# A change to a kernel

A Trainium2 kernel in raw Bass. Each change is traced through the code before it is run; then its result is given, and at the end why.

## The inputs

From the reference program:

~~~python
D_MODEL = 2048
BATCH = 1
SEQ = 256
DEPTH = 1
CHUNK = 64
EPS = 1e-6
GLA_HEADS = 4
GLA_DK = 128
GLA_DV = 256
GLA_GATE_RANK = 16
GLA_GATE_TAU = 16.0
GDN_HEADS = 8
GDN_DK = 128
GDN_DV = 128
GDN_CONV = 4
MIX_WIDTH = GLA_HEADS * GLA_DV + GDN_HEADS * GDN_DV
GLA_QK = GLA_HEADS * GLA_DK
GLA_V = GLA_HEADS * GLA_DV
GDN_QK = GDN_HEADS * GDN_DK
GDN_V = GDN_HEADS * GDN_DV
SPLIT_SIZES = (GLA_QK, GLA_QK, GLA_V, GLA_GATE_RANK, GLA_V,
               GDN_QK, GDN_QK, GDN_V, GDN_HEADS, GDN_HEADS, GDN_V)
IN_COLS = sum(SPLIT_SIZES)
D_FF = ((8 * D_MODEL // 3 + 255) // 256) * 256
kernel_name = "hybrid_gla_gated_deltanet_block"
_drawn_inputs = setup_inputs
def setup_inputs(seed: int = 0) -> dict:
    key = jax.random.key(seed)
    ks = jax.random.split(key, 20)
    f32 = jnp.float32
    def nrm(k, shape, scale):
        return jax.random.normal(k, shape, f32) * scale
    def gain(k, n):
        return 1.0 + 0.02 * jax.random.normal(k, (n,), f32)
    dt = jnp.exp(jax.random.uniform(ks[9], (GDN_HEADS,), f32, np.log(1e-3), np.log(1e-1)))
    dt_bias = dt + jnp.log(-jnp.expm1(-dt))
    return {
        "x": jax.random.normal(ks[0], (BATCH, SEQ, D_MODEL), f32),
        "attn_norm_w": gain(ks[1], D_MODEL),
        "w_in": nrm(ks[2], (D_MODEL, IN_COLS), D_MODEL ** -0.5),
        "gla_gate_w2": nrm(ks[3], (GLA_GATE_RANK, GLA_QK), GLA_GATE_RANK ** -0.5),
        "gla_gate_b": nrm(ks[4], (GLA_QK,), 0.01),
        "gla_norm_w": gain(ks[5], GLA_DV),
        "gdn_conv_w": nrm(ks[6], (GDN_CONV, 2 * GDN_QK + GDN_V), GDN_CONV ** -0.5),
        "gdn_a_log": jnp.log(jax.random.uniform(ks[7], (GDN_HEADS,), f32, 1.0, 16.0)),
        "gdn_dt_bias": dt_bias,
        "gdn_norm_w": gain(ks[8], GDN_DV),
        "w_out": nrm(ks[10], (MIX_WIDTH, D_MODEL), MIX_WIDTH ** -0.5),
        "ffn_norm_w": gain(ks[11], D_MODEL),
        "w_gate": nrm(ks[12], (D_MODEL, D_FF), D_MODEL ** -0.5),
        "w_up": nrm(ks[13], (D_MODEL, D_FF), D_MODEL ** -0.5),
        "w_down": nrm(ks[14], (D_FF, D_MODEL), D_FF ** -0.5),
        "final_norm_w": gain(ks[15], D_MODEL),
    }
def setup_inputs(seed=0):
    import zlib
    import numpy as np
    out = dict(_drawn_inputs(seed))
    spreads = {}
    factors = {'gla_gate_b': 8.0,
     'gla_norm_w': 6.693,
     'gdn_norm_w': 7.032,
     'ffn_norm_w': 4.437,
     'final_norm_w': 2.746}
    for name, (base, spread) in spreads.items():
        noise = np.random.default_rng([zlib.crc32(name.encode()), seed]).standard_normal(out[name].shape)
        drawn = base * np.exp(spread * noise) if base else spread * noise
        out[name] = __import__('jax').numpy.asarray(drawn.astype(out[name].dtype))
    for name, factor in factors.items():
        out[name] = (out[name] * factor).astype(out[name].dtype)
    return out
~~~

## The kernel

This version passes the check below. Parts that the changes do not touch are left out, as marked.

~~~python
from contextlib import ExitStack
import concourse.bass as bass
from concourse import mybir
F32 = mybir.dt.float32
F32R = mybir.dt.float32r
ALU = mybir.AluOpType
ACT = mybir.ActivationFunctionType
AX_X = mybir.AxisListType.X
P = 128
T = 256
NB = T // P
D = 2048
KT = D // P
DFF = 5632
FT = DFF // P
EPS = 1e-6
DK = 128
GLA_HEADS, GDN_HEADS, RANK = 4, 8, 16
TAU = 16.0
TAPS = 4
BASE = 16
# ... lines 22 to 27 stand in the diff
UNIT = 1024
RING = 4
AHEAD = 2
PHASE_STEPS = 32
IN_BLOCKS = [c for p in range(4) for c in (B_K + COLS * p, B_Q + COLS * p, B_V + COLS * p, B_Z + COLS * p)]
IN_BLOCKS += [c for g in range(2) for c in (A_Q + COLS * g, A_K + COLS * g, A_V + 512 * g, A_V + 512 * g + COLS)]
IN_BLOCKS += [A_GATE + COLS * h for h in range(GLA_HEADS)]
NBLK = len(IN_BLOCKS)
BLK_UNITS = KT * COLS // UNIT
NARROW = BLK_UNITS
U_OUT = 1 + NBLK * BLK_UNITS
# ... lines 39 to 41 left out
GU_UNITS = 2 * BLK_UNITS
U_DOWN = U_GU + PAIRS * GU_UNITS
DOWN_UNITS = FT * 512 // UNIT
U_END = U_DOWN + 4 * DOWN_UNITS
def unit_of(ph, s):
    return 16 * ph + s // 2 + (0 if ph == 0 and s < 8 else 1)
def used_after(b):
    return BLK_UNITS if b == 0 else 1 + BLK_UNITS * (b + 1)
def evicted_after(b):
    return 1 if b == 0 else b + 2
# ... lines 52 to 58 stand in the diff
        def sb(name, words, dt=F32, stack=ctx):
            return stack.enter_context(nc.sbuf_tensor(name, [P, words], dt))
        def sem(name):
            return ctx.enter_context(nc.semaphore(name))
        def cut(t, at, *shape):
            n = 1
            for s in shape:
                n *= s
            v = t[:, at:at + n]
            if len(shape) == 2:
                return v.rearrange("p (a b) -> p a b", a=shape[0])
            if len(shape) == 3:
                return v.rearrange("p (a b c) -> p a b c", a=shape[0], b=shape[1])
            return v
# ... lines 73 to 77 left out
        big = sb("big", NB * D)
# ... lines 79 to 84 left out
        hhi, hlo = cut(hhi_t, 0, KT, T), cut(hlo_t, 0, KT, T)
        resid = cut(big, 0, NB, D)
# ... lines 87 to 93 left out
        mhi, mlo = cut(mhi_t, 0, KT, T), cut(mlo_t, 0, KT, T)
        consts = sb("consts", 8 * P, stack=mix_scope)
        mask = cut(consts, 0, 8, P)
        msum_t = sb("msum", 9 * P, F32R, mix_scope)
        msum = cut(msum_t, 0, 9, P)
        after, upto = msum[:, 0, :].bitcast(F32), msum[:, 8, :].bitcast(F32)
        kqv = cut(big, 0, 6, T)
        convd = cut(big, 6 * T, 6, T)
        sumsq = cut(big, 12 * T, 4, T)
        gkd = big[:, 0:2048].rearrange("p (b l t) -> p b l t", b=2, l=8)
        gqd = big[:, 2048:4096].rearrange("p (b l t) -> p b l t", b=2, l=8)
        work = sb("work", 2048, stack=mix_scope)
        convin = cut(work, 0, 6, T + TAPS - 1)
        gexp, gprod = cut(work, 0, 8, P), cut(work, 1024, 8, P)
        gdn_a = sb("gdn_a", 2048, stack=mix_scope)
        vtok, ktok = cut(gdn_a, 0, 4, P), cut(gdn_a, 512, 4, P)
        wup, ylow = cut(gdn_a, 1024, 4, P), cut(gdn_a, 1536, 4, P)
# ... lines 111 to 115 left out
        gam, bgam = cut(gdn_c, 0, 4, P), cut(gdn_c, 512, 4, P)
        attn, nmat, t1 = cut(gdn_c, 1024, 4, P), cut(gdn_c, 1536, 4, P), cut(gdn_c, 2048, 4, P)
# ... lines 118 to 120 left out
        stage = cut(gdn_c, 0, 2, 512)
        gdn_d = sb("gdn_d", 7 * 256 + 3 * 512, stack=mix_scope)
        z0, z1, z0d = cut(gdn_d, 0, 2, P), cut(gdn_d, 256, 2, P), cut(gdn_d, 512, 2, P)
        state, vnew = cut(gdn_d, 768, 2, P), cut(gdn_d, 1024, 2, P)
        qdec, ecum = cut(gdn_d, 1280, 2, P), cut(gdn_d, 1536, 2, P)
        gz, orms, omix = cut(gdn_d, 1792, 2, T), cut(gdn_d, 2304, 2, T), cut(gdn_d, 2816, 2, T)
# ... lines 127 to 132 left out
        gq, gk = cut(gq_t, 0, 2, 2, T), cut(gk_t, 0, 2, 2, T)
        gv = gv_t[:, :].rearrange("p (h b v) -> p h b v", h=4, b=2)
        loga_hi, loga_lo = cut(loga_hi_t, 0, NB, 512), cut(loga_lo_t, 0, NB, 512)
        loga = cut(gdn_d, 0, NB, 512)
        msum_in = cut(gdn_d, 1024, 9, P)
        tiny = sb("tiny", 12 * 16, stack=mix_scope)
        ab, gdec, beta, ecol, esuf = (cut(tiny, 32 * 0, 2, 16), cut(tiny, 32, 2, 8), cut(tiny, 48, 2, 8),
                                      cut(tiny, 64, 2, 8), cut(tiny, 80, 2, 8))
        base_t = sb("base", P + BASE, stack=mix_scope)
# ... lines 142 to 148 stand in the diff
        fhi_t = sb("ffhi", FT * T, F32R)
        flo_t = sb("fflo", FT * T, F32R)
        fhi, flo = cut(fhi_t, 0, FT, T), cut(flo_t, 0, FT, T)
        ffn_tmp = sb("ffn_tmp", 3 * 512)
        fgate, fup = ffn_tmp[:, 0:512], ffn_tmp[:, 512:1024]
        fprod = ffn_tmp[:, 1024:1536]
        final_w = sb("final_w", D)
        rb_col = [final_w[:, b * P:(b + 1) * P] for b in range(NB)]
        psd = [ctx.enter_context(nc.psum_tensor(f"psd{i}", [P, 512], F32)) for i in range(2)]
        psm = [ctx.enter_context(nc.psum_tensor(f"psm{i}", [P, 512], F32)) for i in range(6)]
        bank = psd + psm[4:6]
        raw_in = [sem(f"raw_in{i}") for i in range(RING)]
        hi_done, lo_done, unit_used = sem("hi_done"), sem("lo_done"), sem("unit_used")
        x_in = [sem(f"x_in{i}") for i in range(2 * NB)]
        vec_in_sem, gate_in, tiny_in = sem("vec_in"), sem("gate_in"), sem("tiny_in")
        pool_seq, pad_ready, cst_ready, msum_built, consts_ready = (sem("pool_seq"), sem("pad_ready"), sem("cst_ready"),
                                                                    sem("msum_built"), sem("consts_ready"))
        mask_ready = sem("mask_ready")
        ms_act, ms_dve, ms_total, ms_ln = sem("ms_act"), sem("ms_dve"), sem("ms_total"), sem("ms_ln")
        rstd_done, x_scaled0, x_scaled1 = sem("rstd_done"), sem("x_scaled0"), sem("x_scaled1")
        vec_ps, vec_done = sem("vec_ps"), sem("vec_done")
        hT_ps, hT_staged, hT_hi, hT_lo = sem("hT_ps"), sem("hT_staged"), sem("hT_hi"), sem("hT_lo")
        evicted = sem("evicted")
        ab_ps, logit_ps, ab_done, abs_done = sem("ab_ps"), sem("logit_ps"), sem("ab_done"), sem("abs_done")
        lnexp, loga_done, loga_split, gdec_step, act_tiny = sem("lnexp"), sem("loga_done"), sem("loga_split"), sem("gdec_step"), sem("act_tiny")
        cum_ps, cum_exp, tiny_done = sem("cum_ps"), sem("cum_exp"), sem("tiny_done")
        conv_step, silu_done, sq_done = sem("conv_step"), sem("silu_done"), sem("sq_done")
        nsum_ps, ln_done, rn_done, kq_normed = sem("nsum_ps"), sem("ln_done"), sem("rn_done"), sem("kq_normed")
        gu_done, decay_ps, cumb_ps, gam_done, ecum_done = (sem("gu_done"), sem("decay_ps"), sem("cumb_ps"),
                                                           sem("gam_done"), sem("ecum_done"))
# ... lines 179 to 186 stand in the diff
        ks_ps, vnew_done, z1_ps, z1_done = sem("ks_ps"), sem("vnew_done"), sem("z1_ps"), sem("z1_done")
        o_ps, osq_done, osum_ps, oln_done, orms_done, on_done = (sem("o_ps"), sem("osq_done"), sem("osum_ps"),
                                                                 sem("oln_done"), sem("orms_done"), sem("on_done"))
        omix_done, mix_hi, mix_lo = sem("omix_done"), sem("mix_hi"), sem("mix_lo")
        gsum_ps, gexp_done, gkd_done, gqd_done = sem("gsum_ps"), sem("gexp_done"), sem("gkd_done"), sem("gqd_done")
        score_ps, prod_done, gattn_done, cross_done = sem("score_ps"), sem("prod_done"), sem("gattn_done"), sem("cross_done")
        x_again, res_add, ssq_done, ss_done, r_ln, r_done = (sem("x_again"), sem("res_add"), sem("ssq_done"),
                                                             sem("ss_done"), sem("r_ln"), sem("r_done"))
        rcol_done, rb_ps, rb_done = sem("rcol_done"), sem("rb_ps"), sem("rb_done")
        g_scaled, g_silu, u_scaled, f_done, f_hi, f_lo = (sem("g_scaled"), sem("g_silu"), sem("u_scaled"),
                                                          sem("f_done"), sem("f_hi"), sem("f_lo"))
        fw_in, y_ready, stored = sem("fw_in"), sem("y_ready"), sem("stored")
# ... lines 199 to 205 left out
        def _(sp):
            def load(u, src, n=None):
                n = u if n is None else n
                sp.wait_ge(lo_done, n - RING + 1)
                sp.dma_start(ring(raw, u, src.shape[1]), src).then_inc(raw_in[slot(u)], 16)
            def rows(w, k0, nk, c0, nc_):
                return w[k0 * P:(k0 + nk) * P, bass.ds(c0, nc_)].rearrange("(k p) c -> p k c", p=P)
            for n in range(2 * NB):
                b, h = divmod(n, 2)
                at = slice(h * D // 2, (h + 1) * D // 2)
                sp.dma_start(resid[:, b, at], x_tok[:, b, at]).then_inc(x_in[n], 16)
            for u in range(RING):
                sp.dma_start(ring(raw, u, 4), rows(w_in, 4 * u, 4, IN_BLOCKS[0], COLS)).then_inc(raw_in[u], 16)
            sp.wait_ge(lo_done, 1)
            small = ring(raw, NARROW, KT)
            sp.dma_start(small[:, :, 0:RANK], rows(w_in, 0, KT, A_LR, RANK)).then_inc(raw_in[0], 16)
            sp.dma_start(small[:, :, 32:48], rows(w_in, 0, KT, B_A, 16)).then_inc(raw_in[0], 16)
# ... lines 223 to 238 stand in the diff
            for u in range(U_OUT, U_GU):
                c, q = divmod(u - U_OUT, OUT_UNITS)
                load(u, rows(w_out, OUT_ORDER[2 * q], 2, 512 * c, 512))
            with sp.Fori(0, PAIRS) as i:
                for q in range(GU_UNITS):
                    w = w_gate if q < BLK_UNITS else w_up
                    load(U_GU + q, rows(w, 4 * (q % BLK_UNITS), 4, i * COLS, COLS), i * GU_UNITS + (U_GU + q))
            sp.dma_start(final_w[:, :], final_norm_w.partition_broadcast(P)).then_inc(fw_in, 16)
            with sp.Fori(0, 2) as cc:
                for u in range(2 * DOWN_UNITS):
                    c, q = divmod(u, DOWN_UNITS)
                    load(U_DOWN + u, rows(w_down, 2 * q, 2, cc * 1024 + 512 * c, 512),
                         cc * (2 * DOWN_UNITS) + (U_DOWN + u))
            for n in range(4):
                sp.wait_ge(y_ready, n + 1)
                b, h = divmod(n, 2)
                sp.dma_start(out_tok[:, b, 1024 * h:1024 * (h + 1)],
                             resid[:, b, 1024 * h:1024 * (h + 1)]).then_inc(stored, 16)
            sp.wait_ge(stored, 64)
        @block.gpsimd
        def _(pool):
# ... lines 260 to 270 left out
            then(nc.gpsimd.memset(cst[:, 1:2], DK * EPS))
# ... lines 272 to 294 left out
            then(nc.gpsimd.memset(block_neg, -1.0))
            v = block_neg.rearrange("p (n c) -> p n c", c=BASE)
            keep(v, ALU.is_ge, 0, [[-BASE, BLOCKS], [0, BASE]], 1)
            keep(v, ALU.is_ge, BASE - 1, [[BASE, BLOCKS], [0, BASE]], -1)
            nc.gpsimd.memset(cst[:, 2:3], 1.0).then_inc(mask_ready, 1)
            def gla_q(n):
                head, b = divmod(n, 2)
                g, h = divmod(head, 2)
# ... lines 303 to 305 left out
                nc.gpsimd.tensor_tensor(gqd[:, b], gexp, gq[:, g, h:h + 1, b * P:(b + 1) * P].to_broadcast([P, 8, P]),
                                        ALU.mult).then_inc(gqd_done, 1)
            for p in range(4):
                pool.wait_ge(nmat_done, p + 1)
                for i in range(LEVELS):
                    n, lev = LEVELS * p + i, LOG_BASE + i
                    if n >= 2:
                        pool.wait_ge(t1_ps, n - 1)
                    nc.gpsimd.tensor_tensor(nmask[:, n % 2], nmat, mask[:, lev:lev + 1, :].to_broadcast([P, 4, P]),
                                            ALU.mult).then_inc(nmask_done, 1)
# ... lines 316 to 318 left out
        def _(act):
# ... lines 320 to 346 left out
            act.dma_start(alog_b, gdn_a_log.partition_broadcast(P)).then_inc(tiny_in, 16)
            act.dma_start(dtb_b, gdn_dt_bias.partition_broadcast(P)).then_inc(tiny_in, 16)
# ... lines 349 to 378 left out
            def evict(b):
# ... lines 380 to 384 left out
                elif b < 16 and b % 4 < 3:
                    p, j = divmod(b, 4)
# ... lines 387 to 393 left out
                elif b < 24:
                    g, j = divmod(b - 16, 4)
                    if j == 0:
                        copy(gq[:, g], two, scale=DK ** -0.5).then_inc(evicted, 1)
# ... lines 398 to 435 left out
            def out_norm(n, ps, sum_ps, width, dv, s, s0):
                if s == s0:
                    act.wait_ge(o_ps, n + 1)
                    if n:
                        act.wait_ge(on_done, n)
                    nc.scalar.activation(orms, ps, ACT.Square).then_inc(osq_done, 1)
                if s == s0 + 1:
                    act.wait_ge(osum_ps, n + 1)
                    o = orms.rearrange("p a t -> p (a t)")[:, 0:width]
                    rsqrt(o, sum_ps, o, 1.0 / dv, eps_c, oln_done, n + 1, orms_done)
            def gdn(p, s):
                n = p + 1
                if s == 1:
# ... lines 449 to 453 left out
                    rsqrt(sumsq[:, 2:4], psm[1][:, :].rearrange("p (h t) -> p h t", h=2), sumsq[:, 2:4], float(DK),
                          dk_eps_c, ln_done, 2 * p + 2, rn_done)
                if s == 2:
                    act.wait_ge(decay_ps, n)
                    act.wait_ge(cumb_ps, n)
                    nc.scalar.activation(gam, psm[4][:, :].rearrange("p (j t) -> p j t", j=4), ACT.Exp).then_inc(gam_done, 1)
                    nc.scalar.activation(ecum, psm[5][:, 0:T].rearrange("p (h t) -> p h t", h=2), ACT.Exp).then_inc(ecum_done, 1)
                if s == 3:
                    act.wait_ge(vT_ps, n)
# ... lines 463 to 485 stand in the diff
                for hb in range(4):
                    h, b = divmod(hb, 2)
                    head, n = 2 * g + h, 4 * g + hb
                    s0 = 1 + 6 * hb
                    if s == s0:
                        if hb == 0:
                            lnexp_tables()
                        for k in range(2):
# ... lines 494 to 502 left out
                    if b:
                        out_norm(4 + head, psm[5][:, :].rearrange("p (a t) -> p a t", a=2), psm[4][:, T:2 * T], T, 2 * DK,
# ... lines 505 to 508 left out
            for ph in range(7):
                for s in range(PHASE_STEPS):
# ... lines 511 to 513 left out
                    if s % 2 == 0:
                        split_hi(unit_of(ph, s) + AHEAD)
# ... lines 516 to 592 left out
        def _(dve):
            def split_lo(u, n=None):
                n = u if n is None else n
                dve.wait_ge(hi_done, n + 1)
                at = slice(slot(u) * UNIT, (slot(u) + 1) * UNIT)
                nc.vector.tensor_tensor(wlo[:, at], raw[:, at], whi[:, at].bitcast(F32), ALU.subtract).then_inc(lo_done, 1)
            def rms_x(b):
                dve.wait_ge(x_in[2 * b + 1], 16)
                v = resid[:, b, D // 2:]
                nc.vector.tensor_tensor_reduce(gq_t[:, 0:D // 2], v, v, 1.0, 0.0, ALU.mult, ALU.add,
# ... lines 603 to 608 left out
                nc.vector.tensor_scalar(resid[:, b, 0:D // 2], resid[:, b, 0:D // 2], stat[:, 6 + b:7 + b], None, ALU.mult)\
                    .then_inc(x_scaled0, 1)
            def split_hT(n):
                b, g = divmod(n, 4) if n < 8 else ((n - 8) % 2, (n - 8) // 2)
                k, at = slice(4 * g, 4 * g + 4), slice(b * P, (b + 1) * P)
                s = stage[:, n % 2, :].rearrange("p (k t) -> p k t", k=4)
                dve.wait_ge(hT_staged, 4 * n + 4)
                nc.vector.tensor_copy(hhi[:, k, at], s).then_inc(hT_hi, 1)
                dve.wait_ge(hT_hi, n + 1)
                nc.vector.tensor_tensor(hlo[:, k, at], s, hhi[:, k, at].bitcast(F32), ALU.subtract).then_inc(hT_lo, 1)
# ... lines 619 to 625 left out
            def setup(s):
# ... lines 627 to 640 left out
                if s == 12:
# ... lines 642 to 646 left out
                    for b in range(NB):
                        nc.vector.scalar_tensor_tensor(out=gdec[:, b, :], in0=tmp_a[:, b, :], scalar=-1.0, in1=expa,
                                                       op0=ALU.mult, op1=ALU.mult).then_inc(gdec_step, 1)
# ... lines 650 to 658 left out
                if s == 17:
                    dve.wait_ge(cum_exp, 1)
                    dve.wait_ge(gdec_step, 5)
                    nc.vector.tensor_tensor(bsuf, beta, esuf, ALU.mult).then_inc(tiny_done, 1)
                    nc.vector.tensor_scalar(necol, ecol, -1.0, None, ALU.mult).then_inc(tiny_done, 1)
                if s == 24:
                    dve.wait_ge(mask_ready, 1)
                    nc.vector.tensor_tensor(t1[:, 0, :], ident[:, :], block_neg, ALU.mult).then_inc(eye_step, 1)
                    dve.wait_ge(eye_step, 1)
                    nc.vector.tensor_reduce(eye_neg, t1[:, 0, :].rearrange("p (n c) -> p c n", n=BLOCKS), AX_X, ALU.add)\
                        .then_inc(eye_step, 1)
            def conv(p, j):
# ... lines 671 to 677 left out
                for tap in range(TAPS):
                    for h in range(2):
# ... lines 680 to 682 left out
                        if tap == 0:
                            ins = nc.vector.tensor_scalar(dst, src, conv_w[:, c:c + 1], None, ALU.mult)
                        else:
                            dve.wait_ge(conv_step, 24 * p + 8 * j + 2 * tap - 1 + h)
                            ins = nc.vector.scalar_tensor_tensor(out=dst, in0=src, scalar=conv_w[:, c:c + 1], in1=dst,
                                                                 op0=ALU.mult, op1=ALU.add)
                        ins.then_inc(conv_step, 1)
            def square(p, j):
                dve.wait_ge(silu_done, 3 * p + j + 1)
                if p:
                    dve.wait_ge(kq_normed, 2 * p)
                nc.vector.tensor_tensor(sumsq[:, 2 * j:2 * j + 2], kqv[:, 2 * j:2 * j + 2], kqv[:, 2 * j:2 * j + 2],
                                        ALU.mult).then_inc(sq_done, 1)
            def decays(p):
# ... lines 697 to 701 left out
                for j in range(4):
                    h, b = divmod(j, 2)
                    nc.vector.tensor_scalar(gam[:, j, :], upto, gdec[:, b, 2 * p + h:2 * p + h + 1], None, ALU.mult)\
                        .then_inc(gu_done, 1)
            base_steps = 2 + 4 * (BASE - 1)
            def gdn(p, s):
                n = p + 1
                if s in (1, 2):
                    j = s - 1
                    dve.wait_ge(rn_done, 2 * p + j + 1)
                    nc.vector.tensor_tensor(kqv[:, 2 * j:2 * j + 2], kqv[:, 2 * j:2 * j + 2], sumsq[:, 2 * j:2 * j + 2],
                                            ALU.mult).then_inc(kq_normed, 1)
                if s == 2:
                    dve.wait_ge(gam_done, n)
                    for j in range(4):
                        h, b = divmod(j, 2)
                        nc.vector.scalar_tensor_tensor(out=bgam[:, j, :], in0=gam[:, j, :],
                                                       scalar=beta[:, b, 2 * p + h:2 * p + h + 1], in1=upto,
                                                       op0=ALU.mult, op1=ALU.mult).then_inc(bgam_done, 1)
                if s == 3:
                    dve.wait_ge(bgam_done, 4 * n)
                    dve.wait_ge(kk_ps, n)
                    nc.vector.tensor_tensor(nmat, psm[0][:, :].rearrange("p (j t) -> p j t", j=4), bgam, ALU.mult)\
                        .then_inc(nmat_done, 1)
                    dve.wait_ge(nmat_done, n)
                    nc.vector.tensor_tensor(t1, nmat, block_neg.unsqueeze(1).to_broadcast([P, 4, P]), ALU.mult)\
                        .then_inc(base_step, 1)
                    dve.wait_ge(base_step, base_steps * p + 1)
                    nc.vector.tensor_reduce(base_n, t1.rearrange("p j (n c) -> p j c n", n=BLOCKS), AX_X, ALU.add)\
                        .then_inc(base_n_done, 1)
# ... lines 732 to 747 stand in the diff
                                            block_neg.rearrange("p (n c) -> p n c", n=BLOCKS).unsqueeze(1)
                                            .to_broadcast([P, 4, BLOCKS, BASE]), ALU.mult).then_inc(w_done, 1)
                if s == 4:
                    dve.wait_ge(qk_ps, n)
                    nc.vector.tensor_tensor(attn, psm[1][:, :].rearrange("p (j t) -> p j t", j=4), bgam, ALU.mult)\
                        .then_inc(attn_done, 1)
# ... lines 754 to 761 stand in the diff
                            .then_inc(y_done, 1)
# ... lines 763 to 793 stand in the diff
            def gla(g, s):
                for hb in range(4):
                    h, b = divmod(hb, 2)
                    head, n = 2 * g + h, 4 * g + hb
                    s0 = 1 + 6 * hb
                    if s == s0 + 1:
                        dve.wait_ge(gexp_done, 2 * n + 2)
                        if n >= 2:
                            dve.wait_ge(score_ps, n - b)
                        nc.vector.tensor_tensor(gkd[:, b], gexp, gk[:, g, h:h + 1, b * P:(b + 1) * P].to_broadcast([P, 8, P]),
                                                ALU.mult).then_inc(gkd_done, 1)
                    if s == s0 + 5:
# ... lines 806 to 808 left out
                        for k in range(2):
                            nc.vector.tensor_tensor(gprod[:, 4 * k:4 * k + 4], psm[2 + k][:, :].rearrange("p (l t) -> p l t", l=4),
                                                    mask[:, 4 * k:4 * k + 4], ALU.mult).then_inc(prod_done, 1)
# ... lines 812 to 816 left out
                    if s == s0 + 9 and b:
                        dve.wait_ge(orms_done, 5 + head)
                        o = orms.rearrange("p a t -> p (a t)")[:, 0:T]
                        for a in range(2):
                            ins = nc.vector.scalar_tensor_tensor(out=gon[:, head, a * T:(a + 1) * T], in0=psm[5][:, a * T:(a + 1) * T],
                                                                 scalar=gla_w[:, a:a + 1], in1=o, op0=ALU.mult, op1=ALU.mult)
                            if a:
                                ins.then_inc(on_done, 1)
            def gate(head, part):
                if part == 0:
# ... lines 827 to 829 left out
                    nc.vector.tensor_tensor(omix, gon[:, head, :].rearrange("p (a t) -> p a t", a=2), gz, ALU.mult)\
                        .then_inc(omix_done, 1)
                else:
                    dve.wait_ge(mix_hi, 5 + head)
                    k = slice(2 * head, 2 * head + 2)
                    nc.vector.tensor_tensor(mlo[:, k, :], omix, mhi[:, k, :].bitcast(F32), ALU.subtract).then_inc(mix_lo, 1)
            for ph in range(7):
                for s in range(PHASE_STEPS):
                    if ph == 0 and s == 8:
                        split_lo(NARROW + AHEAD)
                    if s % 2 == 0:
                        split_lo(unit_of(ph, s) + AHEAD)
# ... lines 842 to 879 left out
            def gate_scale(n):
                two = fgate.rearrange("p (a t) -> p a t", a=2)
                nc.vector.tensor_tensor(two, psd[0][:, :].rearrange("p (a t) -> p a t", a=2),
                                        rb[:, :].unsqueeze(1).to_broadcast([P, 2, T]), ALU.mult).then_inc(g_scaled, 1)
            def up_and_product(n, lo_out, hi_in):
                dve.wait_ge(unit_used, n * GU_UNITS + (U_GU + GU_UNITS))
                nc.vector.tensor_tensor(fup.rearrange("p (a t) -> p a t", a=2), psd[1][:, :].rearrange("p (a t) -> p a t", a=2),
                                        rb[:, :].unsqueeze(1).to_broadcast([P, 2, T]), ALU.mult).then_inc(u_scaled, 1)
                dve.wait_ge(u_scaled, n + 1)
                dve.wait_ge(g_silu, n + 1)
                nc.vector.tensor_tensor(fprod, fup, fgate, ALU.mult).then_inc(f_done, 1)
# ... lines 891 to 901 left out
            for b in range(NB):
                nc.vector.tensor_scalar(rb_col[b], ones[:, :], stat[:, 20 + b:21 + b], None, ALU.mult).then_inc(rcol_done, 1)
            for q in range(3, GU_UNITS):
                split_lo(U_GU + q + AHEAD)
                if q == 4:
                    dve.wait_ge(unit_used, U_GU + BLK_UNITS)
# ... lines 908 to 910 left out
            with dve.Fori(1, PAIRS) as i:
                for q in range(GU_UNITS):
                    split_lo(U_GU + q + AHEAD, i * GU_UNITS + (U_GU + q + AHEAD))
                    if q == 4:
                        dve.wait_ge(unit_used, i * GU_UNITS + (U_GU + BLK_UNITS))
# ... lines 916 to 927 left out
            for n in range(4):
                b, h = divmod(n, 2)
                v = resid[:, b, 1024 * h:1024 * (h + 1)]
                nc.vector.scalar_tensor_tensor(out=v, in0=v, scalar=stat[:, 20 + b:21 + b],
                                               in1=final_w[:, 1024 * h:1024 * (h + 1)], op0=ALU.mult, op1=ALU.mult)\
                    .then_inc(y_ready, 1)
        @block.tensor
        def _(pe):
            def mm(o, w, m, start=True, stop=True):
                return nc.tensor.matmul(o, w, m, start=start, stop=stop, skip_group_check=True)
            def three(o, wh, wl, xh, xl, start, stop):
                mm(o, wh, xh, start, False)
                mm(o, wh, xl, False, False)
                return mm(o, wl, xh, False, stop)
# ... lines 942 to 950 left out
            for n in range(8):
                b, g = divmod(n, 4)
# ... lines 953 to 956 left out
            def dense(ps, u, k0, half, tokens_on_partitions=False, signal=True):
                wh, wl = ring(whi, u, 4), ring(wlo, u, 4)
                for k in (2 * half, 2 * half + 1):
                    kt = k0 + k
                    for a in range(2):
                        o = ps[:, a * T:(a + 1) * T]
                        start, stop = kt == 0 and a == 0, kt == KT - 1
                        at = slice(a * P, (a + 1) * P)
                        if tokens_on_partitions:
                            mm(o, hhi[:, kt, at], wh[:, k, :], start, False)
                            mm(o, hhi[:, kt, at], wl[:, k, :], False, False)
                            ins = mm(o, hlo[:, kt, at], wh[:, k, :], False, stop)
                        else:
                            ins = three(o, wh[:, k, at], wl[:, k, at], hhi[:, kt, :], hlo[:, kt, :], start, stop)
                if half:
                    ins.then_inc(unit_used, 1)
            def setup(s):
                if s == 9:
# ... lines 975 to 980 left out
                    for b in range(NB):
                        mm(psm[1 + b][:, :], lowrank[0:RANK, b * P:(b + 1) * P], w2_sb, True, False)
                        mm(psm[1 + b][:, :], ones[0:1, :], gb_sb, False, True).then_inc(logit_ps, 1)
                if s == 15:
                    pe.wait_ge(gdec_step, 5)
                    pe.wait_ge(consts_ready, 1)
                    mm(psm[3][:, 0:16], upto, gdec.rearrange("p b h -> p (b h)"))
                    mm(psm[3][:, 16:32], after, gdec.rearrange("p b h -> p (b h)")).then_inc(cum_ps, 1)
            def gdn(p, s):
                n = p + 1
                if s == 0:
# ... lines 992 to 994 left out
                    for j in range(2):
                        pe.wait_ge(sq_done, 2 * p + j + 1)
                        mm(psm[j][:, :], ones[:, :], sumsq[:, 2 * j:2 * j + 2].rearrange("p h t -> p (h t)")).then_inc(nsum_ps, 1)
                if s == 1:
# ... lines 999 to 1002 left out
                    mm(psm[4][:, :], after, gam.rearrange("p j t -> p (j t)")).then_inc(decay_ps, 1)
                    mm(psm[5][:, 0:T].rearrange("p (h t) -> p h t", h=2), ones[:, :],
                       gam.rearrange("p (h b) t -> p h b t", b=2)[:, :, 1, :]).then_inc(cumb_ps, 1)
                    for j in range(4):
                        h, b = divmod(j, 2)
                        ins = nc.tensor.transpose(psm[2][:, j * P:(j + 1) * P], kqv[:, 4 + h, b * P:(b + 1) * P], ident[:, :])
                    ins.then_inc(vT_ps, 1)
                if s == 3:
                    pe.wait_ge(kq_normed, 2 * p + 1)
                    for j in range(4):
                        h, b = divmod(j, 2)
# ... lines 1014 to 1016 left out
                    for j in range(4):
                        h, b = divmod(j, 2)
                        k = kqv[:, h, b * P:(b + 1) * P]
                        ins = mm(psm[0][:, j * P:(j + 1) * P], k, k)
                    ins.then_inc(kk_ps, 1)
                if s == 4:
                    pe.wait_ge(kq_normed, 2 * n)
                    for j in range(4):
                        h, b = divmod(j, 2)
# ... lines 1026 to 1039 stand in the diff
                        pe.wait_ge(ktok_done, n)
                        for j in range(4):
                            ins = mm(psm[3][:, j * P:(j + 1) * P], nmask[:, (LEVELS * p + i) % 2, j, :], ylow[:, j, :])
                        ins.then_inc(t1_ps, 1)
# ... lines 1044 to 1051 stand in the diff
                            ins.then_inc(yd_ps, 1)
# ... lines 1053 to 1081 stand in the diff
                        o = psm[4][:, h * T:(h + 1) * T]
                        mm(o[:, 0:P], z0[:, h, :], attn[:, 2 * h, :])
# ... lines 1084 to 1090 stand in the diff
                for hb in range(4):
                    h, b = divmod(hb, 2)
                    head, n = 2 * g + h, 4 * g + hb
                    s0 = 1 + 6 * hb
                    if s == s0:
                        if n == 0:
                            pe.wait_ge(mask_ready, 1)
                            pe.wait_ge(loga_split, 2)
                            pe.wait_ge(s_done, 4)
                        for k in range(2):
# ... lines 1101 to 1103 left out
                            mm(psm[k][:, :], loga_hi[:, b, head * P:(head + 1) * P], sums, True, False)
                            mm(psm[k][:, :], loga_lo[:, b, head * P:(head + 1) * P], sums, False, True).then_inc(gsum_ps, 1)
                    if s == s0 + 4:
# ... lines 1107 to 1112 left out
                        for lev in range(7):
                            i = lev + 1 - b
                            mm(psm[2 + lev // 4][:, (lev % 4) * P:(lev % 4 + 1) * P], gkd[:, b, i, :], gqd[:, b, i, :])
                        at = slice(b * P, (b + 1) * P)
                        ins = mm(psm[3][:, 3 * P:], gk[:, g, h, at], gq[:, g, h, at])
                        if b:
                            pe.wait_ge(on_done, 4 + head)
                            ins = mm(psm[4][:, 0:P], gkd[:, 0, 0, :], gqd[:, 1, 7, :])
                        ins.then_inc(score_ps, 1)
                    if s == s0 + 7 and b:
# ... lines 1123 to 1125 left out
                        for a in range(2):
                            o = psm[5][:, a * T:(a + 1) * T]
                            c = slice(a * P, (a + 1) * P)
                            mm(o, gv[:, head, 0, c], gattn[:, h, 0:2, :].rearrange("p i t -> p (i t)"), a == 0, False)
                            ins = mm(o[:, P:T], gv[:, head, 1, c], gattn[:, h, 2, :], False, True)
                        ins.then_inc(o_ps, 1)
                    if s == s0 + 8 and b:
                        pe.wait_ge(osq_done, 5 + head)
                        mm(psm[4][:, T:2 * T], ones[:, :], orms[:, 0, :], True, False)
                        mm(psm[4][:, T:2 * T], ones[:, :], orms[:, 1, :], False, True).then_inc(osum_ps, 1)
            for ph in range(7):
                for s in range(PHASE_STEPS):
                    blk, half = 4 * ph + s // 8, s % 2
                    u = unit_of(ph, s)
# ... lines 1140 to 1158 left out
            def dense_rows(first_bank, u, act_hi, act_lo, tiles, first, last):
                wh, wl = ring(whi, u, 2), ring(wlo, u, 2)
                for k in range(2):
                    kt = tiles[k]
                    for b in range(NB):
                        at = slice(b * P, (b + 1) * P)
                        o = bank[first_bank + b][:, :]
                        mm(o, act_hi[:, kt, at], wh[:, k, :], first and k == 0, False)
                        mm(o, act_hi[:, kt, at], wl[:, k, :], False, False)
                        ins = mm(o, act_lo[:, kt, at], wh[:, k, :], False, last and k == 1)
# ... lines 1169 to 1189 left out
            def gate_or_up(ps, u, q):
                for half in range(2):
                    dense(ps, u, 4 * (q % BLK_UNITS), half)
            for q in range(GU_UNITS):
# ... lines 1194 to 1199 left out
                gate_or_up(psd[q // BLK_UNITS], u, q)
# ... lines 1201 to 1205 left out
                if q == 3:
                    pe.wait_ge(rcol_done, 2)
                    for b in range(NB):
                        ins = mm(psm[0][:, b * P:(b + 1) * P], rb_col[b], ident[:, :])
                    ins.then_inc(rb_ps, 1)
            with pe.Fori(1, PAIRS) as i:
                for q in range(GU_UNITS):
# ... lines 1213 to 1217 left out
                    gate_or_up(psd[q // BLK_UNITS], U_GU + q, q)
# ... lines 1219 to 1231 left out
def kernel(**inputs):
# ... lines 1233 to 1238 left out
    for name in _INS:
        a = _np.ascontiguousarray(inputs[name])
        arrays[f"in_{name}_dram"] = a
        args.append(nc.dram_tensor(f"in_{name}_dram", a.shape, _mybir.dt.from_np(a.dtype), kind="ExternalInput").ap())
    args.append(nc.dram_tensor("out_0_dram", (1, T, D), _mybir.dt.float32, kind="ExternalOutput").ap())
# ... lines 1244 to 1246 left out
~~~

## The check

Each version is built for the chip and then run in the instruction-level simulator with its race detector on. The run must end, and the outputs must be finite and agree with the reference within bounds. A version can fail by a data race, a semaphore race, a deadlock, NaN or inf, wrong values, a read of memory that it has not written, or a refusal by the build. The simulator fills memory that was never written with NaN and refuses most reads of bytes that still belong to an earlier tile.

## Change 1, to the kernel above

~~~diff
--- before.py
+++ after.py
@@ -22,6 +22,7 @@
 LOG_BASE = 4
 LEVELS = 7 - LOG_BASE
 BLOCKS = P // BASE
+LOWER = BASE // 2
 A_Q, A_K, A_V, A_LR, A_GATE = 0, 512, 1024, 2048, 2064
 B_Q, B_K, B_V, B_A, B_Z = 3088, 4112, 5136, 6160, 6176
 COLS = 256
@@ -52,7 +53,6 @@
 OUT_ORDER = list(range(8, KT)) + list(range(8))
 def hybrid_block(nc, x, attn_norm_w, w_in, gla_gate_w2, gla_gate_b, gla_norm_w, gdn_conv_w, gdn_a_log,
                  gdn_dt_bias, gdn_norm_w, w_out, ffn_norm_w, w_gate, w_up, w_down, final_norm_w, out):
-    base_dram = nc.dram_tensor("base_dram", (BLOCKS, BASE, 4, BASE), F32).ap()
     x_tok = x.rearrange("a (b p) d -> p (a b) d", p=P)
     out_tok = out.rearrange("a (b p) d -> p (a b) d", p=P)
     with ExitStack() as ctx:
@@ -142,7 +142,7 @@
         block_neg = base_t[:, 0:P]
         eye_neg = base_t[:, P:P + BASE]
         base_n, base_w = cut(gdn_a, 1536, 4, BASE), cut(gdn_a, 1536 + 4 * BASE, 4, BASE)
-        base_rows = cut(big, 12 * T, BASE, 4, BASE)
+        sel = [cut(big, 12 * T, LOWER, 4, BASE), cut(big, 12 * T + 2 * BASE * BASE, LOWER, 4, LOWER)]
         bsuf, necol, tmp_a, tmp_b = cut(tiny, 96, 2, 8), cut(tiny, 112, 2, 8), cut(tiny, 128, 2, 8), cut(tiny, 144, 2, 8)
         alog_b, dtb_b, expa = tiny[:, 160:168], tiny[:, 168:176], tiny[:, 176:184]
         mix_scope.close()
@@ -179,8 +179,8 @@
         bgam_done, vT_ps, kT_ps, kk_ps, qk_ps = sem("bgam_done"), sem("vT_ps"), sem("kT_ps"), sem("kk_ps"), sem("qk_ps")
         vtok_done, ktok_done, nmat_done, attn_done, qdec_done = (sem("vtok_done"), sem("ktok_done"), sem("nmat_done"),
                                                                  sem("attn_done"), sem("qdec_done"))
-        neg_ready, eye_step, base_n_done, base_out, base_in, base_step = (
-            sem("neg_ready"), sem("eye_step"), sem("base_n_done"), sem("base_out"), sem("base_in"), sem("base_step"))
+        neg_ready, eye_step, base_n_done, sel_done, rows_ps, base_step = (
+            sem("neg_ready"), sem("eye_step"), sem("base_n_done"), sem("sel_done"), sem("rows_ps"), sem("base_step"))
         nmask_done, w_done, wT_ps, y_done = sem("nmask_done"), sem("w_done"), sem("wT_ps"), sem("y_done")
         t1_ps, t1_done, wd_ps, yd_ps = sem("t1_ps"), sem("t1_done"), sem("wd_ps"), sem("yd_ps")
         z0_ps, z0_done, z0d_done, s_ps, s_done = sem("z0_ps"), sem("z0_done"), sem("z0d_done"), sem("s_ps"), sem("s_done")
@@ -223,16 +223,6 @@
             for u in range(NARROW + 1, U_OUT):
                 b, q = divmod(u - 1, BLK_UNITS)
                 load(u, rows(w_in, 4 * q, 4, IN_BLOCKS[b], COLS))
-                p, at = divmod(u - unit_of(1, 0), 4 * BLK_UNITS)
-                if 0 <= p < 4 and at == 6:
-                    sp.wait_ge(base_n_done, p + 1)
-                    sp.dma_start(base_dram.rearrange("n s j t -> (n s) j t"), base_n).then_inc(base_out, 16)
-                if 0 <= p < 4 and at == 7:
-                    sp.wait_ge(base_out, 16 * (p + 1))
-                    sp.wait_ge(kq_normed, 2 * (p + 1))
-                    for n in range(BLOCKS):
-                        sp.dma_start(base_rows[n * BASE:(n + 1) * BASE],
-                                     base_dram[n:n + 1].partition_broadcast(BASE)).then_inc(base_in, 16)
             sp.wait_ge(score_ps, 8)
             for b in range(NB):
                 sp.dma_start(resid[:, b, :], x_tok[:, b, :]).then_inc(x_again, 16)
@@ -463,23 +453,23 @@
                     copy(vtok, psm[2][:, :].rearrange("p (j t) -> p j t", j=4)).then_inc(vtok_done, 1)
                     act.wait_ge(kT_ps, n)
                     copy(ktok, psm[3][:, :].rearrange("p (j t) -> p j t", j=4)).then_inc(ktok_done, 1)
-                if s == 13:
+                if s == 15:
                     act.wait_ge(wT_ps, n)
                     copy(ylow, psm[2][:, :].rearrange("p (j t) -> p j t", j=4)).then_inc(y_done, 1)
-                if 14 <= s < 20 and s % 2 == 0:
-                    act.wait_ge(t1_ps, LEVELS * p + (s - 12) // 2)
+                if 16 <= s < 22 and s % 2 == 0:
+                    act.wait_ge(t1_ps, LEVELS * p + (s - 14) // 2)
                     copy(t1, psm[3][:, :].rearrange("p (j t) -> p j t", j=4)).then_inc(t1_done, 1)
-                if s == 20:
+                if s == 22:
                     act.wait_ge(z0_ps, n)
                     copy(z0, psm[0][:, 0:T].rearrange("p (h t) -> p h t", h=2)).then_inc(z0_done, 1)
-                if s == 21:
+                if s == 23:
                     act.wait_ge(s_ps, n)
                     copy(state, psm[1][:, 0:T].rearrange("p (h t) -> p h t", h=2)).then_inc(s_done, 1)
-                if s == 23:
+                if s == 25:
                     act.wait_ge(z1_ps, n)
                     copy(z1, psm[3][:, 0:T].rearrange("p (h t) -> p h t", h=2)).then_inc(z1_done, 1)
-                out_norm(p, psm[4][:, :].rearrange("p (h t) -> p h t", h=2), psm[5][:, :], 512, DK, s, 24)
-                if s == 26:
+                out_norm(p, psm[4][:, :].rearrange("p (h t) -> p h t", h=2), psm[5][:, :], 512, DK, s, 26)
+                if s == 28:
                     act.wait_ge(omix_done, n)
                     copy(mhi[:, 8 + 2 * p:10 + 2 * p, :], omix).then_inc(mix_hi, 1)
             def gla(g, s):
@@ -732,16 +722,25 @@
                     if p == 0:
                         dve.wait_ge(eye_step, 2)
                     nc.vector.tensor_copy(base_w, eye_neg.unsqueeze(1).to_broadcast([P, 4, BASE])).then_inc(base_step, 1)
-                if s == 8:
-                    dve.wait_ge(base_in, 16 * BLOCKS * n)
-                if 8 <= s < 13:
-                    for r in range(3 * (s - 8), 3 * (s - 8) + 3):
+                if s == 3:
+                    dve.wait_ge(base_n_done, n)
+                    for i in range(2):
+                        cols = slice(LOWER * i, BASE)
+                        nc.vector.tensor_tensor(sel[i], base_n[:, :, cols].unsqueeze(1).to_broadcast([P, LOWER, 4, BASE - LOWER * i]),
+                                                eye_neg[:, LOWER * i:LOWER * (i + 1)].unsqueeze(2).unsqueeze(3)
+                                                .to_broadcast([P, LOWER, 4, BASE - LOWER * i]), ALU.mult).then_inc(sel_done, 1)
+                if 5 <= s < 15:
+                    for r in range((s - 5) * 3 // 2, (s - 4) * 3 // 2):
+                        i = r // LOWER
+                        if r % LOWER == 0:
+                            dve.wait_ge(rows_ps, 2 * p + i + 1)
+                        row = psm[4 + i][:, 0:LOWER * 4 * (BASE - LOWER * i)].rearrange("p (s j t) -> p s j t", s=LOWER, j=4)
                         for j in range(4):
                             dve.wait_ge(base_step, base_steps * p + (4 * r + j - 1 if r else 2))
-                            nc.vector.scalar_tensor_tensor(out=base_w[:, j, r + 1:], in0=base_rows[:, r, j, r + 1:],
+                            nc.vector.scalar_tensor_tensor(out=base_w[:, j, r + 1:], in0=row[:, r % LOWER, j, r + 1 - LOWER * i:],
                                                            scalar=base_w[:, j, r:r + 1], in1=base_w[:, j, r + 1:],
                                                            op0=ALU.mult, op1=ALU.add).then_inc(base_step, 1)
-                if s == 12:
+                if s == 14:
                     dve.wait_ge(base_step, base_steps * n)
                     nc.vector.tensor_tensor(wup.rearrange("p j (n c) -> p j n c", n=BLOCKS),
                                             base_w.unsqueeze(2).to_broadcast([P, 4, BLOCKS, BASE]),
@@ -754,8 +753,8 @@
                     dve.wait_ge(ecum_done, n)
                     dve.wait_ge(kq_normed, 2 * n)
                     nc.vector.tensor_tensor(qdec, kqv[:, 2:4, P:T], ecum, ALU.mult).then_inc(qdec_done, 1)
-                if 14 <= s < 20 and s % 2:
-                    i = (s - 14) // 2
+                if 16 <= s < 22 and s % 2:
+                    i = (s - 16) // 2
                     if i < LEVELS - 1:
                         dve.wait_ge(yd_ps, (LEVELS - 1) * p + i + 1)
                         nc.vector.tensor_tensor(ylow, ylow, psm[5][:, :].rearrange("p (j t) -> p j t", j=4), ALU.subtract)\
@@ -763,31 +762,31 @@
                     dve.wait_ge(wd_ps, LEVELS * p + i + 1)
                     nc.vector.tensor_tensor(wup, wup, psm[4][:, :].rearrange("p (j t) -> p j t", j=4), ALU.subtract)\
                         .then_inc(w_done, 1)
-                if s == 20:
+                if s == 22:
                     dve.wait_ge(z0_done, n)
                     if p == 0:
                         dve.wait_ge(tiny_done, 2)
                     for h in range(2):
                         nc.vector.tensor_scalar(z0d[:, h, :], z0[:, h, :], bsuf[:, 0, 2 * p + h:2 * p + h + 1], None,
                                                 ALU.mult).then_inc(z0d_done, 1)
-                if s == 22:
+                if s == 24:
                     dve.wait_ge(ks_ps, n)
                     for h in range(2):
                         nc.vector.scalar_tensor_tensor(out=vnew[:, h, :], in0=psm[2][:, h * P:(h + 1) * P],
                                                        scalar=necol[:, 1, 2 * p + h:2 * p + h + 1], in1=vtok[:, 2 * h + 1, :],
                                                        op0=ALU.mult, op1=ALU.add).then_inc(vnew_done, 1)
-                if s == 25:
+                if s == 27:
                     dve.wait_ge(orms_done, n)
                     if p:
                         dve.wait_ge(mix_lo, p)
                     nc.vector.tensor_tensor(omix, psm[4][:, :].rearrange("p (h t) -> p h t", h=2), orms, ALU.mult)\
                         .then_inc(on_done, 1)
-                if s == 26:
+                if s == 28:
                     dve.wait_ge(on_done, n)
                     dve.wait_ge(evicted, evicted_after(4 * p + 3))
                     nc.vector.scalar_tensor_tensor(out=omix, in0=omix, scalar=gdn_w, in1=gz, op0=ALU.mult, op1=ALU.mult)\
                         .then_inc(omix_done, 1)
-                if s == 27:
+                if s == 29:
                     dve.wait_ge(mix_hi, n)
                     k = slice(8 + 2 * p, 10 + 2 * p)
                     nc.vector.tensor_tensor(mlo[:, k, :], omix, mhi[:, k, :].bitcast(F32), ALU.subtract).then_inc(mix_lo, 1)
@@ -1026,14 +1025,20 @@
                         at = slice(b * P, (b + 1) * P)
                         ins = mm(psm[1][:, j * P:(j + 1) * P], kqv[:, h, at], kqv[:, 2 + h, at])
                     ins.then_inc(qk_ps, 1)
-                if s == 13:
+                if s == 5:
+                    pe.wait_ge(ecum_done, n)
+                    for i in range(2):
+                        pe.wait_ge(sel_done, 2 * p + i + 1)
+                        mm(psm[4 + i][:, 0:LOWER * 4 * (BASE - LOWER * i)], block_neg,
+                           sel[i].rearrange("p s j t -> p (s j t)")).then_inc(rows_ps, 1)
+                if s == 15:
                     pe.wait_ge(w_done, (1 + LEVELS) * p + 1)
                     pe.wait_ge(vtok_done, n)
                     for j in range(4):
                         ins = nc.tensor.transpose(psm[2][:, j * P:(j + 1) * P], wup[:, j, :], ident[:, :])
                     ins.then_inc(wT_ps, 1)
-                if 14 <= s < 20:
-                    i = (s - 14) // 2
+                if 16 <= s < 22:
+                    i = (s - 16) // 2
                     if s % 2 == 0:
                         pe.wait_ge(nmask_done, LEVELS * p + i + 1)
                         pe.wait_ge(y_done, LEVELS * p + i + 1)
@@ -1044,8 +1049,6 @@
                     else:
                         pe.wait_ge(t1_done, LEVELS * p + i + 1)
                         pe.wait_ge(w_done, (1 + LEVELS) * p + 1 + i)
-                        if i == 0:
-                            pe.wait_ge(ecum_done, n)
                         if i < LEVELS - 1:
                             for j in range(4):
                                 ins = mm(psm[5][:, j * P:(j + 1) * P], wup[:, j, :], t1[:, j, :])
@@ -1053,29 +1056,29 @@
                         for j in range(4):
                             ins = mm(psm[4][:, j * P:(j + 1) * P], t1[:, j, :], wup[:, j, :])
                         ins.then_inc(wd_ps, 1)
-                if s == 20:
+                if s == 22:
                     pe.wait_ge(w_done, (1 + LEVELS) * n)
                     for h in range(2):
                         ins = mm(psm[0][:, h * P:(h + 1) * P], wup[:, 2 * h, :], vtok[:, 2 * h, :])
                     ins.then_inc(z0_ps, 1)
-                if s == 21:
+                if s == 23:
                     pe.wait_ge(z0d_done, 2 * n)
                     pe.wait_ge(attn_done, n)
                     for h in range(2):
                         ins = mm(psm[1][:, h * P:(h + 1) * P], ktok[:, 2 * h, :], z0d[:, h, :])
                     ins.then_inc(s_ps, 1)
-                if s == 22:
+                if s == 24:
                     pe.wait_ge(s_done, n)
                     for h in range(2):
                         ins = mm(psm[2][:, h * P:(h + 1) * P], kqv[:, h, P:T], state[:, h, :])
                     ins.then_inc(ks_ps, 1)
-                if s == 23:
+                if s == 25:
                     pe.wait_ge(vnew_done, 2 * n)
                     pe.wait_ge(t1_done, LEVELS * n)
                     for h in range(2):
                         ins = mm(psm[3][:, h * P:(h + 1) * P], wup[:, 2 * h + 1, :], vnew[:, h, :])
                     ins.then_inc(z1_ps, 1)
-                if s == 24:
+                if s == 26:
                     pe.wait_ge(z1_done, n)
                     pe.wait_ge(qdec_done, n)
                     for h in range(2):
@@ -1084,7 +1087,7 @@
                         mm(o[:, P:T], z1[:, h, :], attn[:, 2 * h + 1, :], True, False)
                         ins = mm(o[:, P:T], state[:, h, :], qdec[:, h, :], False, True)
                     ins.then_inc(o_ps, 1)
-                if s == 25:
+                if s == 27:
                     pe.wait_ge(osq_done, n)
                     mm(psm[5][:, :], ones[:, :], orms.rearrange("p a t -> p (a t)")).then_inc(osum_ps, 1)
             def gla(g, s):
~~~

### Trace

1. Hunks in order.
- Constants: `LOWER = 8`.
- `base_dram` is removed. `base_rows` becomes `sel`, two views in `big` from word 12*T.
- Semaphores `base_out`/`base_in` become `sel_done`/`rows_ps`.
- SP: the store, the eight broadcasts and their waits are removed.
- ACT: W-transpose copy, t1, z0, state, z1, out_norm and the `mhi` copy move two steps later.
- DVE: `sel` products at s 3, the substitution at s 5..14 reading `psm[4]`/`psm[5]`, `wup` at s 14, the rest two later.
- PE: new products at s 5 into banks psm[4] and psm[5], the rest two later, and one `ecum_done` wait moved.

2. Do the new products compute the old broadcast? The old `base_rows` gave partition (n,c) the row `base_n[(n s), j, t]`. `eye_neg[p, s]` is the block-wise sum of identity times `block_neg`, so it is -1 where p mod 16 = s and 0 elsewhere. `sel[i][p,s,j,t]` is therefore -base_n on one partition of each block. The product contracts over p with `block_neg`, which is -1 within a block, so output partition m gets (+1) times the row 8i+s of its own block. The signs cancel and each sum has one non-zero term. Same values as before.

3. Sizes. sel[0] is 8*4*16 = 512 words at 3072..3583. sel[1] starts at 3072+2*256 = 3584 and is 8*4*8 = 256 words, ending at 3839. Both lie inside `sumsq` (3072..4095) without overlapping each other. Outputs are 512 fp32 (exactly one bank) and 256 fp32. Both matmul operands are fp32 and start at partition 0. DVE reads PSUM through `in0` only; `in1` and the scalar are SBUF, within the Trainium skill's PSUM rule of one PSUM tensor input. The `sel` product has three free dims, as does the existing `wup` product with its [P, 4, BLOCKS, BASE] broadcast.

4. Substitution range. `range((s-5)*3//2, (s-4)*3//2)` gives s=5: 0; s=6: 1,2; s=7: 3; s=8: 4,5; s=9: 6; s=10: 7,8; s=14: 13,14. Rows 0..14 are each done once, 60 updates. At r=7 the slice is `row[:,7,j,8:]`, 8 words against `base_w[:, j, 8:]`. At r=8, i=1, it is `row[:,0,j,1:]`, columns 9..15, against `base_w[:, j, 9:]`. At r=14 it is index 7, one column, against column 15. sel[1] has columns 8..15 only, and rows 8 and up need nothing lower. Lengths and columns agree.

5. Count of `base_step`: t1 gives 1, the copy gives 2, then 60 more, 62 = `base_steps`. For r=1, j=0 the wait is 62p+3, met by r=0, j=0. The new products increment `sel_done`, so this chain is undisturbed. At s 14 the wait is 62n, the full total.

6. Who writes the operands of `sel`? `base_n` comes from the reduce, and the block waits `base_n_done` n, one increment per phase. `eye_neg` is covered by `eye_step, 2` waited in phase p=0 just above. `block_neg` for PE is written by Pool before `mask_ready`; DVE waited on that before making `eye_neg`, and PE waits `sel_done`, so the order carries over.

7. Can `sel` overwrite `sumsq` while it is still needed? Its PE and ACT users end before `rn_done`, which DVE waits for at s 1 and 2. The last reader is the DVE normalise of `sumsq[:, 2:4]` at s 2. After it DVE issues four `bgam` ops, and s 3 waits `bgam_done, 4 * n`. The skill gives VectorE as strict FIFO, so the earlier read has finished when the later `bgam` ops have. The removed SP wait on `kq_normed` served the DMA only.

8. In the other direction, can `square(p+1)` overwrite `sel` while PE reads it? DVE waits `rows_ps` 2p+1 at s 5 and 2p+2 at s 10, after which PE has read both. The call site of `square` is left out. The old version read `base_rows` from the same words through s 12 on the same DVE stream, so a `square` earlier than that in the phase would already have destroyed it; s 10 is earlier than s 12. `gqd` in phase 5 follows the gsum matmuls, which PE issues long after s 5 of phase 4.

9. Banks psm[4] and psm[5] at s 5. The earlier contents are decay and cumulative sums, read by ACT into `gam` then `ecum`. PE waits `ecum_done, n`; ACT is FIFO, so `gam`'s read is also over. Next PE writes there come at s 17 (wd, yd), after `pe.wait_ge(w_done, (1 + LEVELS) * p + 1 + i)`. That first increment is `wup` at s 14, after `base_step` 62n, so every DVE read of the rows is complete. No access to a bank overlaps. The removed `ecum_done` wait at i=0 is subsumed by the one at s 5.

10. Does s 5 create a cycle? PE s 5 needs DVE s 3 and ACT s 2. DVE s 3 needs `kk_ps` from PE s 3. DVE s 4 needs `qk_ps` from PE s 4, and DVE s 5 needs PE s 5. All dependencies point to an earlier or the same step, and weight splits run two units ahead. No cycle.

11. Shifted chain. PE 15 transposes, ACT 15 copies. At s 16 ACT waits `LEVELS*p + 1`, PE produces i=0; at s 20 it waits 3p+3, PE i=2. DVE at 17, 19, 21 uses i=0,1,2. z0 is PE/ACT/DVE 22; state 23; ks and vnew 24; z1 25; o 26 with `out_norm(…, 26)`; osum PE 27, ACT 27, DVE 27; omix and `mhi` 28; `mlo` 29. Every engine moved together, and 29 < 32.

12. Risk in the shift: the SiLU into `kqv` for pair p+1 must follow `ks_ps`, now at s 24 and not 22. Those ACT lines are left out. A SiLU issued on ACT before the state copy at s 23 and waiting on `ks_ps` would lock. The V block's dense work ends only at s 23, so its convolution and SiLU come later; the K and Q placement is not printed. Nothing printed shows a conflict. `gz` for the next pair comes from the block ending at s 31, after omix at 28.

13. `base_n`/`base_w` lie under `ylow`. ACT writes `ylow` at s 15 after `wT_ps`, which follows `w_done`, hence after the last `base_w` read; the `sel` reads of `base_n` are earlier still. In the next phase `base_n` is written after DVE waited `wd_ps` at s 21, issued on PE after the last `ylow` read.

14. SP: the removed waits went with the removed DMAs, and no printed line still waits on `base_in` or `base_out`. Loads stay gated by `lo_done`, and `resid` reload by `score_ps, 8`.

15. Weighing: values, counts, banks and reuse all close on printed lines. The riskiest new access is the PE write of psm[4]/psm[5] at s 5 and the DVE reads of it, closed by `ecum_done, n` before and `w_done` after. The remaining doubt is the hidden SiLU and `square` placement against the two-step shift. The forecast is a pass.

Verdict before the run: it passes the check (chance of passing: 85 in 100).

### Result

The version passed the check.

## Why change 1 passed

A near version failed with a data race:

~~~text
PsumBankConflict: PSUM bank conflict (core 0): PE WRITE(psm5) and the earlier Activation READ(psm5) both use PSUM bank 7, partitions 0-31, and nothing orders them: the earlier instruction is Activation instruction #98 and engine PE is only synchronized with Activation instructions through #97.
Prior Instruction I-1143 : ACT Activation out=[dt.float32@gdn_d_set+1536:[[3328, 128], [1, 256]]] in=[dt.float32@psm5_set:[[512, 128], [1, 256]], 0, 1, 0] func=ActivationFunctionType.Exp  update:S[ecum_done]++1
[cut]
~~~

From that version to this one:

~~~diff
--- before.py
+++ after.py
@@ -1027,4 +1027,5 @@
                     ins.then_inc(qk_ps, 1)
                 if s == 5:
+                    pe.wait_ge(ecum_done, n)
                     for i in range(2):
                         pe.wait_ge(sel_done, 2 * p + i + 1)
@@ -1049,6 +1050,4 @@
                         pe.wait_ge(t1_done, LEVELS * p + i + 1)
                         pe.wait_ge(w_done, (1 + LEVELS) * p + 1 + i)
-                        if i == 0:
-                            pe.wait_ge(ecum_done, n)
                         if i < LEVELS - 1:
                             for j in range(4):
~~~

The place most easily broken is PE's new write of `psm[4]` and `psm[5]` at s 5. Before this change PE next wrote those banks in the level products, behind `if i == 0: pe.wait_ge(ecum_done, n)`. The new `rows_ps` products write them far earlier, while ACT may still be reading `psm[5]` into `ecum`. The moved `pe.wait_ge(ecum_done, n)` at s 5 keeps it right.

The near version kept the wait at i == 0. Its message names PE's write of psm5 against the Activation Exp that increments `ecum_done`, and says PE is synchronized only through #97. That is likely the `gam` Exp: DVE waits `gam_done` at s 2 before it issues `sel`, so `sel_done` orders that read of `psm[4]`. DVE's own wait on `ecum_done` stands at s 4, after `sel`, so `sel_done` does not cover #98.

The deciding rule comes from the message and the PSUM skill page: two engines must be ordered on one bank and quadrant.

On the far side, PE rewrites both banks only after `w_done`, which `wup` raises once `base_step` has reached 62n, when every row has been read. A run of the near version on a chip: not run; the page says such an overlap raises `PSUM_COLLISION`.

The trace in hindsight. The forecast was right. Step 9 decided it: it named the early write of `psm[4]` and `psm[5]`, the `ecum_done` wait before it and `w_done` after it, and the near run shows that the first wait is needed. Recounted: 15 rows times 4 gives 60 updates, 62 with the two before them; the `sel` views end at words 3583 and 3839 inside `sumsq`. Step 8 leaned on the unprinted call site of `square`, and step 12 on the unprinted placement of the SiLU; the pass settles both for the simulator.

To carry over. When a new matmul writes a PSUM bank earlier than any write before it, list every engine that still reads that bank and check that a wait reaches each reader's own increment or one on a later compute instruction of the same engine, since a chain through another engine may cover one reader and miss the next.
